# State-space mixer, convolution modules and gated feed-forward layers over 1024 tokens

A Trainium2 kernel in Tile, and a series of changes to it. Each change is traced through the code, then its result is given.

The kernel holds a 1024-wide residual stream for 1024 tokens as two blocks of 512 columns and sends both through a state-space mixer, convolution modules, feed-forward layers and a final norm. Work is cut into `Unit` objects; `run` arranges them in the list `q`, and `emit` calls them in that order, issuing weight loads ahead of use. For the projections, TensorE multiplies operands split into float32r high and low parts, while ScalarE, VectorE and GpSimd do activations, elementwise work and splitting. Most SBUF working tiles come from the `big`, `half` and `small` slot lists and PSUM banks from `bank`, which cycles through the sets named by `banks`. All semaphores are generated from the program order of the reads and writes of each tile.

## The inputs

The reference program's inputs, by name, type and shape:

~~~text
x: float32 [1, 1024, 1024]
ssm_norm: float32 [1, 1024]
ssm_w_in: float32 [1, 1024, 5152]
ssm_conv_w: float32 [1, 4, 3072]
ssm_conv_b: float32 [1, 3072]
ssm_dt_bias: float32 [1, 32]
ssm_a_log: float32 [1, 32]
ssm_d: float32 [1, 32]
ssm_gate_norm: float32 [1, 2048]
ssm_w_out: float32 [1, 2048, 1024]
cv_norm: float32 [1, 1024]
cv_w_pw1: float32 [1, 1024, 2048]
cv_b_pw1: float32 [1, 2048]
cv_dw_w: float32 [1, 31, 1024]
cv_dw_b: float32 [1, 1024]
cv_ln_g: float32 [1, 1024]
cv_ln_b: float32 [1, 1024]
cv_w_pw2: float32 [1, 1024, 1024]
cv_b_pw2: float32 [1, 1024]
ffn_norm: float32 [2, 1024]
ffn_w_gate: float32 [2, 1024, 2816]
ffn_w_up: float32 [2, 1024, 2816]
ffn_w_down: float32 [2, 2816, 1024]
final_norm: float32 [1024]
~~~

## The kernel

This version passes the check below. Parts that the changes do not touch are left out, as marked.

~~~python
from collections import deque
from contextlib import ExitStack
import concourse.bass as bass
import concourse.tile as tile
from concourse import mybir
from concourse.masks import make_identity
F32 = mybir.dt.float32
F32R = mybir.dt.float32r
AF = mybir.ActivationFunctionType
ALU = mybir.AluOpType
AX = mybir.AxisListType
PSUM = bass.MemoryType.PSUM
P = 128
L = 1024
D = 1024
T = 512
KD = D // P
NG = 4
NZ = T // P
DFF = 2816
NF = DFF // P
EPS = 1e-5
_PAR = [("ssm_norm", 8), ("conv_w", 96), ("conv_b", 24), ("gate", 16), ("dskip", 16),
        ("cv_norm", 8), ("b_pw1", 16), ("dw_w", 248), ("dw_b", 8), ("ln_g", 8), ("ln_b", 8),
        ("b_pw2", 8), ("ffn_norm", 16), ("final", 8), ("a_log", 32), ("dt_bias", 1)]
PAR_OFF = {}
# ... lines 27 to 30 left out
PAR_N = _o
NBIG = 17
NHALF = 3
NSMALL = 6
AHEAD = 1
BOOST = 60
NR = 2
HALO = 30
TW = HALO + T
HT = T // 2
MM = 0.2315
MH = 0.119
class Slots:
    def __init__(self, pool, prefix, n, shape):
        self.pool, self.prefix, self.shape = pool, prefix, shape
        self.free = deque(range(n))
        self.own = {}
        self.cnt = 0
    def new(self, name, dt=F32):
        assert self.free, [x[2] for x in self.own.values()]
        i = self.free.popleft()
        self.cnt += 1
        t = self.pool.tile(self.shape, dt, tag=f"{self.prefix}{i}", name=f"{name}_{self.prefix}{self.cnt}")
        self.own[id(t)] = (i, t, name)
        return t
    def drop(self, *ts):
        for t in ts:
            i = self.own.pop(id(t))[0]
            self.free.append(i)
class Unit:
    def __init__(self, run, load=None, t=0.0, pre=()):
        self.run, self.load, self.t, self.pre, self.then = run, load, t, pre, None
def weave(main, fill):
    out, n, m, j = [], len(main), len(fill), 0
    for i, f in enumerate(main):
        out.append(f)
        want = (i + 1) * m // n
        out += fill[j:want]
        j = want
    return out
def put(q, *at):
    out = []
    for i in range(len(q) + 1):
        for k, units in at:
            if (k if k >= 0 else len(q) + k) == i:
                out += units
        out += q[i:i + 1]
    return out
def at(units, places):
    return [(p, units[i:i + 1] if i < len(places) - 1 else units[i:]) for i, p in enumerate(places)]
class Trunk:
    def __init__(self, ctx, tc, io):
        self.tc, self.nc, self.io = tc, tc.nc, io
        self.cp = ctx.enter_context(tc.tile_pool(name="cp", bufs=1))
        self.wp = ctx.enter_context(tc.tile_pool(name="wp", bufs=1))
        self.ps = ctx.enter_context(tc.tile_pool(name="ps", bufs=1, space=PSUM))
        self.banks(mm=(0, 1, 2, 3), ss=(4, 5, 6, 7))
        self.big = Slots(self.cp, "b", NBIG, [P, 4, T])
        self.half = Slots(self.cp, "x", NHALF, [P, 4, HT])
        self.small = Slots(self.cp, "s", NSMALL, [P, T])
        self.n = 0
        self.weng = None
    def nm(self, s):
        self.n += 1
        return f"{s}_{self.n}"
    def banks(self, **use):
        self.use, self.turn = use, dict.fromkeys(use, 0)
    def bank(self, tag):
        if tag not in self.use:
            tag = "all" if "all" in self.use else "mm"
        i = self.use[tag][self.turn[tag] % len(self.use[tag])]
        self.turn[tag] += 1
        return self.ps.tile([P, T], F32, tag=f"p{i}", name=self.nm(f"p{i}"))
    def bank2(self):
        return self.bank("all")
    def consts(self):
        nc, cp = self.nc, self.cp
        self.c_sf, self.c_sr = self.big.new("sf"), self.big.new("sr", F32R)
        ff, fr = (x.rearrange("p a t -> p (a t)") for x in (self.c_sf, self.c_sr))
        self.le, self.cw, self.gh, self.ea = ff[:, :P], ff[:, P:P + 120], ff[:, 256:272], ff[:, 272:304]
        self.dtns = [ff[:, 304 + 128 * i:432 + 128 * i] for i in range(2)]
        self.dtk = ff[:, 560:944].rearrange("p (i c) -> p i c", c=128)
        self.raws = [ff[:, 944 + 516 * i:944 + 516 * i + T + 3] for i in range(2)]
        self.gtr, self.sel = fr[:, :P], fr[:, P:P + 512].rearrange("p (q c) -> p q c", c=64)
        self.er = fr[:, 640:1664].rearrange("p (i t) -> p i t", t=T)
        self.dtr = fr[:, 1664:1920].rearrange("p (i c) -> p i c", c=128)
        self.ndt = self.nraw = 0
        self.par = cp.tile([P, PAR_N], F32, name="par")
        nc.sync.dma_start(self.par, self.io["par"])
        self.ident = cp.tile([P, P], F32, name="ident")
        make_identity(nc, self.ident)
        tmp = self.small.new("fill")
        one, gt = tmp[:, :P], tmp[:, P:2 * P]
        nc.gpsimd.memset(one, 1.0)
        self.onesr = cp.tile([P, P], F32R, name="onesr")
        nc.vector.tensor_copy(self.onesr, one)
        self.ones = self.onesr.bitcast(F32)
        nc.gpsimd.affine_select(out=self.le, in_=one, pattern=[[1, P]], compare_op=ALU.is_ge,
                                fill=0.0, base=0, channel_multiplier=-1)
        nc.gpsimd.affine_select(out=gt, in_=one, pattern=[[-1, P]], compare_op=ALU.is_gt,
                                fill=0.0, base=0, channel_multiplier=1)
        nc.vector.tensor_copy(self.gtr, gt)
        self.small.drop(tmp)
    def selects(self):
        nc = self.nc
        tmp = self.small.new("selo")
        selo = tmp.rearrange("h (q c) -> h q c", c=64)
        nc.gpsimd.memset(selo, 1.0)
        for g in range(NG):
            s = selo[32 * g:32 * g + 8]
            nc.gpsimd.affine_select(out=s, in_=s, pattern=[[1, 8], [0, 64]], compare_op=ALU.is_equal,
                                    fill=0.0, base=0, channel_multiplier=-1)
        nc.vector.tensor_copy(self.sel, selo)
        self.small.drop(tmp)
    def halves(self):
        nc, cp = self.nc, self.cp
        o = PAR_OFF["conv_w"]
        nc.vector.tensor_scalar(self.cw, self.par[:, o:o + 120], 0.5, None, op0=ALU.mult)
        self.spare = cp.tile([P, 1], F32, name="spare")
        self.halo = cp.tile([P, 8, HALO], F32, name="halo")
        o = PAR_OFF["gate"]
        nc.vector.tensor_scalar(self.gh, self.par[:, o:o + 16], 0.5, None, op0=ALU.mult)
    def warm(self, n):
        acc = self.bank("mm")
        for _ in range(n):
            self.nc.tensor.matmul(acc[:, :P], self.ones, self.ones, start=True, stop=True)
    def pcol(self, name, i, n=1):
        o = PAR_OFF[name] + i
        return self.par[:, o:o + n]
    def split(self, hi, lo, src, eng=None):
        self.nc.scalar.activation(hi, src, AF.Copy)
        (eng or self.nc.vector).tensor_tensor(lo, src, hi.bitcast(F32), ALU.subtract)
    def weight(self, src, kk, cols=P, into=None):
        nc = self.nc
        st = self.wp.tile([P, 8, P], F32, tag="wst", bufs=2, name=self.nm("wst"))
        stv = st.rearrange("p k c -> p (k c)")[:, :kk * cols].rearrange("p (k c) -> p k c", c=cols)
        nc.sync.dma_start(stv, src)
        out = []
        for k0 in range(0, kk, 4):
            n = min(4, kk - k0)
            if into is None:
                hi = self.wp.tile([P, 4, P], F32R, tag="whi", bufs=4, name=self.nm("whi"))
                lo = self.wp.tile([P, 4, P], F32R, tag="wlo", bufs=4, name=self.nm("wlo"))
            else:
                hi, lo = (into[:, i + k0 // 4].rearrange("p (k c) -> p k c", c=P) for i in (0, 2))
            self.split(hi[:, :n, :cols], lo[:, :n, :cols], stv[:, k0:k0 + n], self.weng)
            out += [(hi[:, k, :cols], lo[:, k, :cols]) for k in range(n)]
        return out
    def gemm(self, acc, w, rhs):
        n, tot = 0, 3 * len(w)
        for (wh, wl), (xh, xl) in zip(w, rhs):
            for a, b in ((wl, xh), (wh, xl), (wh, xh)):
                self.nc.tensor.matmul(acc, a, b, start=n == 0, stop=n == tot - 1)
                n += 1
    def sq_add(self, key, x, pool=False, add=None):
        nc = self.nc
        w = x.shape[-1]
        def square(to):
            if pool:
                nc.gpsimd.tensor_tensor(to, x, x, ALU.mult)
            else:
                nc.scalar.activation(to, x, AF.Square)
# ... lines 193 to 201 left out
    def sqrt_table(self, s):
        self.nc.scalar.activation(self.spare, s[:, :1], AF.Sqrt)
    def rstd_a(self, key, n, tag="ss", nz=NZ):
# ... lines 205 to 210 left out
        w = self.cp.tile([P, 16], F32, tag="stat", bufs=3, name=self.nm("stat"))
# ... lines 212 to 218 left out
        rh = self.cp.tile([P, NZ], F32R, tag="rh", bufs=3, name=self.nm("rh"))[:, :nz]
# ... lines 220 to 226 left out
        return dg
    def rstd_b(self, dg, tag="ss", nz=NZ):
        bc = self.bank(tag)[:, :nz * P]
        for k, d in enumerate(dg):
            self.nc.tensor.matmul(bc, self.onesr, d[:, :nz * P], start=k == 0, stop=k == 1)
        self.small.drop(*dg)
        return bc
    def hv(self, b):
        return [self.h[b][d // 4][:, d % 4] for d in range(KD)]
    def norm_u(self, b, gname, g0=0, keep=None, pool=(), whole=False):
        nc = self.nc
        st = {}
        def first():
            st["dg"] = self.rstd_a(("h", b), D)
        def second(d0):
            if d0 == 0:
                st["bc"] = self.rstd_b(st["dg"])
                if keep is not None:
                    nc.scalar.activation(keep, st["bc"], AF.Copy)
                if b in self.UB:
                    self.big.drop(*self.UB.pop(b))
                self.U[b], self.UB[b] = [], []
                if whole:
                    self.RU[b] = [self.big.new("ru"), self.big.new("ru")]
            bigs = self.UB[b]
            for d in range(d0, d0 + 2):
                if d % 4 == 0:
                    bigs += [self.big.new("uhi", F32R), self.big.new("ulo", F32R)]
                hi, lo = bigs[-2][:, d % 4], bigs[-1][:, d % 4]
                t = self.RU[b][d // 4][:, d % 4] if whole else self.small.new("un")
                nc.vector.scalar_tensor_tensor(t, self.hv(b)[d], self.pcol(gname, g0 + d), st["bc"],
                                               op0=ALU.mult, op1=ALU.mult)
                self.split(hi, lo, t, nc.gpsimd if d in pool else None)
                if not whole:
                    self.small.drop(t)
                self.U[b].append((hi, lo))
        return [Unit(first)] + [Unit(lambda d=d: second(d)) for d in range(0, KD, 2)]
# ... lines 264 to 276 left out
    def drop_u(self, b):
        return Unit(lambda: self.big.drop(*self.UB.pop(b)))
    def load_x(self, b):
        for q in range(2):
            t = self.cp.tile([P, 4, T], F32, name=f"h{b}{q}")
            self.h[b].append(t)
            for j in range(4):
                self.nc.sync.dma_start(t[:, j], self.io["xT"][4 * q + j, :, b * T:(b + 1) * T])
    def x_sums(self, b):
        for x in self.hv(b):
            self.sq_add(("h", b), x, True, self.nc.gpsimd)
    def mixer_setup(self):
        nc = self.nc
        b = self.big
        self.c_am = b.new("am", F32R)
        self.c_em = b.new("em")
        self.c_xd = b.new("xd")
        self.c_H = b.new("H")
        self.c_bc = b.new("bct")
        self.c_ms = b.new("ms")
        self.mix_bigs = [self.c_sf, self.c_sr, self.c_am, self.c_em, self.c_xd, self.c_H, self.c_bc, self.c_ms]
        self.EM = [self.c_em[:, 0], self.c_em[:, 1], self.c_ms[:, 3]]
        self.EB = self.c_em[:, 2:4].rearrange("p a (j z l) -> p (a j) z l", z=2, l=P)
        self.XDT = [self.c_xd[:, 0], self.c_xd[:, 1]]
        self.XDD = [self.c_xd[:, 2], self.c_xd[:, 3]]
        self.CBM, self.BTOK, self.HT = (self.c_ms[:, i] for i in range(3))
        self.nE = self.nA = 0
        self.carry = self.cp.tile([P, 24, 3], F32, name="carry")
        self.XS, self.SZ, self.YN = {}, {}, {}
    def dt_path(self, b, u=None, fac=None):
        st = {}
        def load():
            st["w"] = self.weight(self.io["w_dt"], 8, 32)
        def gemm():
            st["acc"] = self.bank("mm")
            self.gemm(st["acc"][:32], st["w"], self.U[b] if u is None else u)
        return [Unit(gemm, load), Unit(lambda: self.dt_pre(b, st["acc"], fac)), Unit(lambda: self.dt_post(b))]
    def dt_pre(self, b, acc, fac):
# ... lines 315 to 332 left out
        ts(m, v, 0.0, None, op0=ALU.max)
        stt(e, m, -2.0, v, op0=ALU.mult, op1=ALU.add)
        nc.scalar.activation(e, e, AF.Exp)
        ts(t, e, 2.0, None, op0=ALU.add)
        nc.vector.reciprocal(t, t)
        tt(t, t, e, ALU.mult)
        tt(t2, t, t, ALU.mult)
        ts(p, t2, 1.0 / 15, None, op0=ALU.mult)
        for c in (13, 11, 9, 7, 5, 3):
            stt(p, p, 1.0 / c, t2, op0=ALU.add, op1=ALU.mult)
        stt(p, p, 1.0, t, op0=ALU.add, op1=ALU.mult)
        stt(dt, p, 2.0, m, op0=ALU.mult, op1=ALU.add)
        self.small.drop(sa, sb)
    def dt_post(self, b):
        nc, dt = self.nc, self.dtn
        tt, stt = nc.vector.tensor_tensor, nc.vector.scalar_tensor_tensor
        k, ar, ea = self.dtk, self.dtr, self.ea
        a, dd, et = (k[:, i] for i in range(3))
        nc.scalar.activation(ea, self.pcol("a_log", 0, 32), AF.Exp)
        stt(a.rearrange("p (z h) -> p z h", h=32), dt.rearrange("p (z h) -> p z h", h=32), -1.0,
            ea.unsqueeze(1).to_broadcast([P, NZ, 32]), op0=ALU.mult, op1=ALU.mult)
        nc.scalar.activation(ar[:, 0], a, AF.Copy)
        tt(ar[:, 1], a, ar[:, 0].bitcast(F32), ALU.subtract)
        q = self.bank("ss")
        nc.tensor.matmul(q[:, :128], self.gtr.bitcast(F32), a, start=True, stop=True)
        nc.tensor.matmul(q[:, 128:256], self.ones, a, start=True, stop=True)
        nc.scalar.activation(dd, q[:, :128], AF.Exp)
        tt(dd, dd, dt, ALU.mult)
        nc.scalar.activation(et, q[:, 128:256], AF.Exp)
        z3 = lambda x: x.rearrange("p (z h) -> p z h", h=32)
        self.dt, self.dd, self.et = z3(dt), z3(dd), z3(et)
        ap = self.small.new("apad")
        apz = ap.rearrange("p (z g h) -> p z g h", z=NZ, h=32)
        nc.gpsimd.memset(ap, 0.0)
        nc.gpsimd.tensor_copy(apz[:, :, :, :8], a.rearrange("p (z g h) -> p z g h", z=NZ, h=8))
        ac = self.bank("ss")
        for z in range(NZ):
            nc.tensor.matmul(ac[:, z * P:(z + 1) * P], ap[:, z * P:(z + 1) * P], self.le, start=True, stop=True)
        self.small.drop(ap)
        e = self.small.new("eacs")
        nc.scalar.activation(e, ac, AF.Exp)
        self.split(self.er[:, 0], self.er[:, 1], e)
        self.small.drop(e)
        self.ah, self.al = z3(ar[:, 0].bitcast(F32)), z3(ar[:, 1].bitcast(F32))
    def conv4(self, b, c, acc, dst, fac=None):
        nc = self.nc
        raw = self.raws[self.nraw % 2]
        self.nraw += 1
        if b == 0:
            nc.gpsimd.memset(raw[:, :3], 0.0)
        else:
            nc.gpsimd.tensor_copy(raw[:, :3], self.carry[:, c])
        if fac is None:
            nc.scalar.activation(raw[:, 3:], acc, AF.Copy)
        else:
            nc.vector.tensor_tensor(raw[:, 3:], acc, fac, ALU.mult)
        if b == 0:
            nc.gpsimd.tensor_copy(self.carry[:, c], raw[:, T:])
        v = self.small.new("v")
        w = lambda k: self.cw[:, 4 * c + k:4 * c + k + 1]
        nc.scalar.activation(v, raw[:, 3:], AF.Identity, scale=w(3), bias=self.cw[:, 96 + c:97 + c])
        for k in (2, 1, 0):
            nc.vector.scalar_tensor_tensor(v, raw[:, k:k + T], w(k), v, op0=ALU.mult, op1=ALU.add)
        nc.scalar.activation(dst, v, AF.Tanh)
        nc.vector.scalar_tensor_tensor(dst, dst, 1.0, v, op0=ALU.add, op1=ALU.mult)
        self.small.drop(v)
    def in_proj(self, i, u=None, fac=None):
        b, g = divmod(i, NG)
        par = i % 2
        W = {}
        def load(n):
            W[n] = self.weight(self.io["w_in"][10 * g + n], 8)
        def gemm(n):
            W["acc", n] = self.bank("mm")
            self.gemm(W["acc", n], W.pop(n), self.U[b] if u is None or n >= NR else u)
        def run(n):
            if ("acc", n) not in W:
# ... lines 410 to 428 left out
    def ssd(self, i):
# ... lines 430 to 432 left out
        BT, CT = self.c_bc[:, par], self.c_bc[:, 2 + par]
        H = self.c_H[:, g]
        zs = lambda z: slice(z * P, (z + 1) * P)
        hs = slice(8 * g, 8 * g + 8)
        st = {}
        tt = nc.vector.tensor_tensor
        r4 = lambda x: x.rearrange("p (j l) -> p j l", l=P)
        r8 = lambda x: x.rearrange("p (h q) -> p h q", q=64)
        head = lambda x, z: x[:, z, hs].unsqueeze(2).to_broadcast([P, 8, 64])
        first = lambda z: b == 0 and z == 0
        last = lambda z: b == 1 and z == NZ - 1
        def prep():
            cb = self.bank("ss")
            for z in range(NZ):
                nc.tensor.matmul(cb[:, zs(z)], BT[:, zs(z)], CT[:, zs(z)], start=True, stop=True)
            tt(r4(self.CBM), r4(cb), self.le.unsqueeze(1).to_broadcast([P, NZ, P]), ALU.mult)
            bt = self.bank("ss")
            for z in range(NZ):
                nc.tensor.transpose(bt[:, zs(z)], BT[:, zs(z)], self.ident)
            nc.scalar.activation(self.BTOK, bt, AF.Copy)
        def A(z):
            for q in range(2):
                amh, aml = self.c_am[:, self.nA % 2], self.c_am[:, 2 + self.nA % 2]
                self.nA += 1
                h4 = slice(8 * g + 4 * q, 8 * g + 4 * q + 4)
                lb = self.le.unsqueeze(1).to_broadcast([P, 4, P])
                nc.gpsimd.tensor_tensor(r4(amh), lb, self.ah[:, z, h4].unsqueeze(2).to_broadcast([P, 4, P]), ALU.mult)
                for k in range(4):
                    h = 8 * g + 4 * q + k
                    nc.scalar.activation(aml[:, zs(k)], self.le, AF.Copy, scale=self.al[:, z, h:h + 1])
                st["am", z, q] = (amh, aml)
            xt = self.bank("ss")
            for j in range(4):
                nc.tensor.transpose(xt[:, zs(j)], self.XS[i][:, j, zs(z)], self.ident)
            tt(r8(self.XDT[z % 2]), r8(xt), head(self.dt, z), ALU.mult)
            if not last(z):
                tt(r8(self.XDD[z % 2]), r8(xt), head(self.dd, z), ALU.mult)
        def B(z):
            for q in range(2):
                amh, aml = st.pop(("am", z, q))
                sg = self.bank("ss")
                nc.tensor.matmul(sg, self.gtr, aml, start=True, stop=False)
                nc.tensor.matmul(sg, self.gtr, amh, start=False, stop=True)
                E = self.EM[self.nE % 3]
                self.nE += 1
                nc.scalar.activation(E, sg, AF.Exp)
                tt(r4(E), r4(E), self.CBM[:, zs(z)].unsqueeze(1).to_broadcast([P, 4, P]), ALU.mult)
                st["m", z, q] = E
        def decay(z):
            w = slice(z * P, (z + 2) * P)
            for a in range(2):
                eb = self.bank("ss")
                for j in range(2):
                    gp = slice(32 * g, 32 * g + 8)
                    lt = self.sel.rearrange("p q c -> p (q c)")[gp, zs(2 * a + j)]
                    o = eb[:, 2 * P * j:2 * P * (j + 1)]
                    nc.tensor.matmul(o, lt, self.er[gp, 1, w], start=True, stop=False)
                    nc.tensor.matmul(o, lt, self.er[gp, 0, w], start=False, stop=True)
                nc.scalar.activation(self.c_em[:, 2 + a], eb, AF.Copy)
        def C(z):
            XS, SZ = self.XS[i], self.SZ[i]
            EB = self.EB[:, :, z % 2]
            if not first(z):
                O = self.bank("ss")
                for j in range(4):
                    nc.tensor.matmul(O[:, zs(j)], H[:, zs(j)], CT[:, zs(z)], start=True, stop=True)
                tt(EB, EB, r4(O), ALU.mult)
            Y = self.bank("ss")
            for q in range(2):
                E = st.pop(("m", z, q))
                for r in range(4):
                    hh = 4 * q + r
                    po = 64 * (hh % 2)
                    nc.tensor.matmul(Y[po:po + 64, zs(hh // 2)], self.XDT[z % 2][:, hh * 64:(hh + 1) * 64],
                                     E[:, zs(r)], start=True, stop=True)
            if not last(z):
                S = self.bank("ss")
                nc.tensor.matmul(S, self.BTOK[:, zs(z)], self.XDD[z % 2], start=True, stop=True)
                if first(z):
                    nc.scalar.activation(H, S, AF.Copy)
                else:
                    nc.gpsimd.tensor_tensor(r8(self.HT), r8(H), head(self.et, z), ALU.mult)
                    tt(H, self.HT, S, ALU.add)
            if not first(z):
                tt(EB, EB, r4(Y), ALU.add)
            for j in range(4):
                src = Y[:, zs(j)] if first(z) else EB[:, j]
                nc.vector.scalar_tensor_tensor(EB[:, j], XS[:, j, zs(z)], self.pcol("dskip", 4 * g + j), src,
                                               op0=ALU.mult, op1=ALU.add)
            tt(SZ[:, :, zs(z)], SZ[:, :, zs(z)], EB, ALU.mult)
            if z == 0:
                self.sums["g", i] = self.small.new("gsum")
            sq = self.small.new("gsq")
            nc.scalar.activation(r4(sq), SZ[:, :, zs(z)], AF.Square, scale=0.5)
            nc.vector.tensor_reduce(self.sums["g", i][:, zs(z)], sq.rearrange("p (j l) -> p l j", l=P),
                                    axis=AX.X, op=ALU.add)
            self.small.drop(sq)
        def t1():
            self.big.drop(self.XS.pop(i))
            st["dg"] = self.rstd_a(("g", i), 512)
        def t2():
            SZ = self.SZ.pop(i)
            bc = self.rstd_b(st["dg"])
            yh, yl = self.big.new("yh", F32R), self.big.new("yl", F32R)
            for j in range(4):
                nc.vector.scalar_tensor_tensor(SZ[:, j], SZ[:, j], self.gh[:, 4 * g + j:4 * g + j + 1], bc,
                                               op0=ALU.mult, op1=ALU.mult)
                self.split(yh[:, j], yl[:, j], SZ[:, j])
            self.big.drop(SZ)
            self.YN[i] = (yh, yl)
        steps = [prep, lambda: A(0), lambda: (B(0), decay(0)), lambda: A(1)]
        for z in range(NZ):
            steps.append(lambda z=z: (C(z), decay(2)) if z == 1 else C(z))
            if z + 1 < NZ:
                steps.append(lambda z=z: B(z + 1))
            if z + 2 < NZ:
                steps.append(lambda z=z: A(z + 2))
        return [Unit(f) for f in steps + [t1, t2]]
    def w_out(self, i):
        b, g = divmod(i, NG)
        W = {}
        def load(d):
            W[d] = self.weight(self.io["w_out"][8 * g + d], 4)
        def run(d):
            yh, yl = self.YN[i]
            acc = self.bank("mm")
            self.gemm(acc, W.pop(d), [(yh[:, j], yl[:, j]) for j in range(4)])
            h = self.hv(b)[d]
            self.nc.vector.tensor_tensor(h, h, acc, ALU.add)
# ... lines 562 to 566 left out
    def sums_u(self, b):
        nc = self.nc
        tt, stt = nc.vector.tensor_tensor, nc.vector.scalar_tensor_tensor
        lo, hi = slice(HT, T), slice(0, HT)
        f32 = lambda x: x.bitcast(F32)
        def join(q):
            if q == 0:
                self.RU[b] = [self.big.new("ru"), self.big.new("ru")]
            h, l = self.UB[b][2 * q:2 * q + 2]
            for j in (slice(0, 2), slice(2, 4)):
                tt(self.RU[b][q][:, j], f32(h[:, j]), f32(l[:, j]), ALU.add)
        def keep(name, x):
            t = self.big.new("tu", F32R)
            v = t.rearrange("p a (x y) -> p (a x) y", y=HT)
            self.split(v[:, :4], v[:, 4:], x)
            self.TU[b][name] = [(v[:, k], v[:, 4 + k]) for k in range(4)]
            self.TB[b].append(t)
        def first():
            r0, r1 = self.RU[b]
            self.TU[b], self.TB[b] = {}, []
            tt(r0[:, :, lo], r0[:, :, lo], r0[:, :, hi], ALU.subtract)
            tt(r0[:, :, hi], r0[:, :, hi], r1[:, :, hi], ALU.subtract)
            stt(r1[:, :, hi], r0[:, :, lo], -1.0, r1[:, :, hi], op0=ALU.mult, op1=ALU.subtract)
            keep("t2", r1[:, :, hi])
        def second():
            r0, r1 = self.RU[b]
            keep("n3", r0[:, :, hi])
            tt(r1[:, :, lo], r1[:, :, lo], r1[:, :, hi], ALU.add)
            keep("t4", r1[:, :, lo])
            self.big.drop(r1)
        def last():
            r0, (uh, ul) = self.RU.pop(b)[0], self.UB[b][:2]
            self.split(uh[:, :, hi], ul[:, :, hi], r0[:, :, lo])
            self.big.drop(r0)
            for name, k0, c in (("b11", 0, lo), ("t1", 0, hi), ("b21", 4, lo), ("b22", 4, hi)):
                self.TU[b][name] = [(h[:, c], l[:, c]) for h, l in self.U[b][k0:k0 + 4]]
        return [Unit(lambda q=q: join(q)) for q in range(2) if b not in self.whole] + [
            Unit(first), Unit(second), Unit(last)]
    def seven(self, b, src, done):
        nc = self.nc
        W, A = {}, {}
        tt, add, sub = nc.vector.tensor_tensor, ALU.add, ALU.subtract
        def fetch():
            W["q"] = self.big.new("wq")
            nc.sync.dma_start(W["q"], src.rearrange("p a k c -> p a (k c)"))
        def sums():
            q, s = W["q"], self.big.new("ws")
            W["s"] = s
            tt(s[:, 1:3], q[:, 0:4:3], q[:, 2:3].to_broadcast([P, 2, T]), add)
            tt(s[:, 0], q[:, 0], s[:, 2], add)
            tt(s[:, 3], q[:, 1], s[:, 0], add)
        def pair(n0, n1, x, last):
            w = self.big.new("wh", F32R)
            self.split(w[:, 0:2], w[:, 2:4], x)
            for i, n in enumerate((n0, n1)):
                W[n] = [tuple(w[:, i + o, k * P:(k + 1) * P] for o in (0, 2)) for k in range(4)]
            W["big", last] = w
        def wa():
            pair("a11", "a12", W["q"][:, 0:2], "a12")
        def wb():
            pair("s2", "s3", W["s"][:, 0:2], "s3")
            hi = self.wp.tile([P, 4, P], F32R, tag="whi", bufs=4, name=self.nm("whi"))
            lo = self.wp.tile([P, 4, P], F32R, tag="wlo", bufs=4, name=self.nm("wlo"))
            flat = lambda x: x.rearrange("p k c -> p (k c)")
            self.split(flat(hi), flat(lo), W["q"][:, 3])
            W["a22"] = [(hi[:, k], lo[:, k]) for k in range(4)]
            self.big.drop(W.pop("q"))
        def wc():
            pair("s1", "s4", W["s"][:, 2:4], "s4")
            self.big.drop(W.pop("s"))
        def product(wn, un, to, more=False):
            n = 0
            for (wh, wl), (xh, xl) in zip(W.pop(wn), self.TU[b][un]):
                for x, y in ((wl, xh), (wh, xl), (wh, xh)):
                    nc.tensor.matmul(to, x, y, start=n == 0 and not more, stop=n == 11, skip_group_check=True)
                    n += 1
            if ("big", wn) in W:
                self.big.drop(W.pop(("big", wn)))
        def p1():
            a, c = self.bank("gs"), self.bank("gs")
            A["a"], A["e"], A["c"] = a[:, :HT], c[:, :HT], c[:, HT:]
            product("a11", "b11", A["a"])
            A["s"] = self.small.new("vw")
            A["v"], A["u"] = A["s"][:, :HT], A["s"][:, HT:]
            nc.scalar.activation(A["v"], A["a"], AF.Copy)
        def p2():
            product("a12", "b21", A["e"])
            A["x"] = self.half.new("hx")
            tt(A["x"][:, 1], A["v"], A["e"], add)
        def p6():
            product("s2", "t2", A["a"], True)
            nc.scalar.activation(A["u"], A["a"], AF.Copy)
        def p7():
            product("s3", "n3", A["c"])
        def p5():
            product("s1", "t1", A["a"], True)
            nc.scalar.activation(A["v"], A["a"], AF.Copy)
            tt(A["x"][:, 2], A["c"], A["v"], sub)
        def p3():
            product("s4", "b22", A["a"], True)
            done(A["a"], (A["x"],))
        def p4():
            product("a22", "t4", A["c"], True)
            tt(A["x"][:, 3], A["c"], A["u"], sub)
            self.small.drop(A.pop("s"))
            done(None, (A["x"],))
        t = 12 * MH
        return {1: Unit(p1, t=t, pre=((12, fetch), (4.5, wa))), 2: Unit(p2, t=t),
                6: Unit(p6, t=t, pre=((9, sums), (4.5, wb))), 7: Unit(p7, t=t),
                5: Unit(p5, t=t, pre=((4.5, wc),)), 3: Unit(p3, t=t), 4: Unit(p4, t=t)}
    def ffn(self, l, f0, nf, blocks, done=(), halves=False, fast=False):
        nc = self.nc
        hid, W = {b: [] for b in blocks}, {}
        def hl(b, f):
            t = hid[b][f // 2]
            return t[:, f % 2], t[:, 2 + f % 2]
        def load_gu(f, s):
            p, m = divmod(f0 + f, 2)
            W[f, s] = self.weight(self.io["w_gu"][l, p, s, :, 2 * m:2 * m + 2].rearrange("p a k c -> p (a k) c"), 8)
# ... lines 686 to 700 left out
        def gate(f, quarter, rest):
            x = W["x", f] = rest[0]
            if quarter is not None:
                nc.scalar.activation(x[:, 0], quarter, AF.Silu)
            else:
                nc.scalar.activation(x[:, 1:], x[:, 1:], AF.Silu)
# ... lines 707 to 717 left out
        def load_dn(d):
            keep = self.big.new("wdn", F32R) if halves else None
            W["d", d] = self.weight(self.io["w_dn"][l, d, :, f0:f0 + nf], nf, into=keep)
        def dn(d, c, part):
            w = W["d", d]
            if d == 1 and done:
# ... lines 724 to 742 left out
    def chain(self, *parts):
        out = list(parts[0][0])
        for (_, dn), nxt in zip(parts, parts[1:] + (None,)):
            out += nxt[0][:2] + dn + nxt[0][2:] if nxt else dn
        return out
    def chain7(self, *parts, free, hold, lag=4, gap=2):
        first, parts = (parts[:1], parts[1:]) if not isinstance(parts[0][0][0], dict) else ((), parts)
        seq = [(u, None) for u in first[0][0]] if first else []
# ... lines 751 to 780 left out
    def cin(self, j):
        return self.ci[j // 3].rearrange("p a t -> p (a t)")[:, j % 3 * TW:(j % 3 + 1) * TW]
    def pw1(self, b):
        nc = self.nc
        W = {}
        def load(j, s):
            W[j, s] = self.weight(self.io["w_pw1"][j, :, s], 8)
# ... lines 788 to 833 left out
    def cnorm(self, b):
# ... lines 835 to 837 left out
        def total():
            s = st["s"] = self.small.new("msum")
            c = cs()
            nc.vector.tensor_tensor(s, c[0], c[1], ALU.add)
            for x in c[2:]:
                nc.vector.tensor_tensor(s, s, x, ALU.add)
        def center(j0):
# ... lines 845 to 848 left out
            for c in cs()[j0:j0 + 4]:
                nc.vector.scalar_tensor_tensor(c, st["mu"], -1.0 / D, c, op0=ALU.mult, op1=ALU.add)
                self.sq_add(("c", b), c)
        def first():
            st["dg"] = self.rstd_a(("c", b), D)
        def second(j0):
# ... lines 855 to 871 left out
    def pw2(self, b):
        nc = self.nc
        W = {}
        def load(d):
            W[d] = self.weight(self.io["w_pw2"][d], 8)
        def run(d):
            acc = self.bank2()
            self.gemm(acc, W.pop(d), self.LU[b])
            h = self.hv(b)[d]
            nc.vector.scalar_tensor_tensor(h, acc, self.pcol("b_pw2", d), h, op0=ALU.add, op1=ALU.add)
            self.sq_add(("h", b), h)
            if d == KD - 1:
                self.big.drop(*self.LB[b])
        return [Unit(lambda d=d: run(d), lambda d=d: load(d), 24 * MM) for d in range(KD)]
    def final(self, b, part=()):
        nc = self.nc
        st = {}
        n = T // 2 if part else T
        t0 = part[0] if part else 0
        def first():
            st["dg"] = self.rstd_a(("h", b) + part, D, nz=n // P)
        def second():
            bc = self.rstd_b(st["dg"], nz=n // P)
            for d in range(KD):
                h = self.hv(b)[d][:, t0:t0 + n]
                nc.vector.scalar_tensor_tensor(h, h, self.pcol("final", d), bc, op0=ALU.mult, op1=ALU.mult)
                nc.sync.dma_start(self.io["yT"][d, :, b * T + t0:b * T + t0 + n], h)
        return [Unit(first), Unit(second)]
    def run(self):
        nc = self.nc
        self.h = {0: [], 1: []}
        self.U, self.UB, self.TU, self.TB, self.RU, self.sums, self.LU, self.LB = ({} for _ in range(8))
        self.whole = set()
        self.ci, self.co = [], {0: [], 1: []}
        call = lambda f, *a: Unit(lambda: f(*a))
        self.consts()
        self.mixer_setup()
        fac = self.small.new("fac")
        raw = []
        dt = self.dt_path(0, raw, fac)
        early, ip = self.in_proj(0, raw, fac)
        dt[0].load()
        self.load_x(0)
        self.warm(10)
        early[0].load()
        u, rb = self.raw_u(0, "ssm_norm")
        self.halves()
        raw += u
        nu = self.norm_u(0, "ssm_norm", 0, fac, (0, 1, 3, 5, 7))
        dt[0].load = early[0].load = None
        q = dt[:1] + nu + early + [call(lambda: self.big.drop(*rb))] + dt[1:] + [call(self.selects)] + ip[:NR]
        q += [call(lambda: self.small.drop(fac))] + ip[NR:]
        q += [call(self.load_x, 1)]
        for i in range(8):
            wo = self.w_out(i - 1) if i else []
            post = []
            if i == 3:
                dtp = self.dt_path(1)
                ip = self.in_proj(4)
                n1 = self.norm_u(1, "ssm_norm")
                fill = [self.drop_u(0)] + put(wo, *at(n1, (0, 2, 3, 4, 6))) + dtp[:1] + ip[:1] + dtp[1:2] + ip[1:]
                post = dtp[2:]
            elif i < 7:
                ip = self.in_proj(i + 1)
                fill = ([call(self.x_sums, 1)] if i == 2 else []) + ip[:3] + wo + ip[3:]
            else:
                ag, ad = self.ffn(0, 18, 4, [0])
                fill = [self.drop_u(1)] + put(wo, *at(self.norm_u(0, "ffn_norm"), (2, 4, 5, 6, 8))) + ag[:6]
            q += weave(self.ssd(i), fill) + post
        q += [Unit(lambda: self.big.drop(*self.mix_bigs)), call(self.phase, 8)]
        fast = lambda *a, **k: self.ffn(*a, fast=True, **k)
        su = self.sums_u(0)
        q += ag[6:] + put(weave(self.w_out(7), ad), *at(su, (1, 3, 5, 8, 16)))
        n1 = self.norm_u(1, "ffn_norm")
        c = self.chain7(fast(0, 0, 6, [0]), fast(0, 6, 6, [0]), fast(0, 12, 4, [0]), fast(0, 16, 2, [0], [0]), free=0, hold=5)
        q += [call(self.phase7)] + put(c, *at(n1, (-11, -9, -7, -5, -3))) + [call(self.phase, 8)]
        n0 = self.norm_u(0, "cv_norm")
        p1, cv = self.pw1(0), self.conv31(0, 1000)
        c = self.chain(self.ffn(0, 8, 7, [1]), self.ffn(0, 15, 7, [1]))
        q += put(c[:2], *at(n0, (0, 1))) + [call(self.phase, 6, nc.gpsimd)]
        for j in range(8):
            q += p1[2 * j:2 * j + 2] + (cv[j:j + 1] if j < 4 else [])
        ln, p2 = self.cnorm(0), self.pw2(0)
        q += cv[4:] + put(c[2:], *at(ln, (-10, -9, -8, -6, -4, -3, -2, -1)))
        q += [call(self.phase, 8)]
        q += put(p2, *at(self.sums_u(1), (2, 3, 4, 5, 6)))
        n0 = self.norm_u(0, "ffn_norm", 8)
        c = self.chain7(fast(0, 0, 6, [1]), fast(0, 6, 2, [1], [1]), free=1, hold=6)
        q += [call(self.phase7)] + put(c, *at(n0, (-13, -11, -9, -7, -5))) + [call(self.phase, 8)]
        n1 = self.norm_u(1, "cv_norm")
        p1, cv = self.pw1(1), self.conv31(1, 1200)
        c = self.chain(self.ffn(1, 0, 7, [0]), self.ffn(1, 7, 7, [0]))
        q += put(c[:2], *at(n1, (0, 1))) + [call(self.phase, 6, nc.gpsimd)]
        for j in range(8):
            q += p1[2 * j:2 * j + 2] + (cv[j:j + 1] if j < 4 else [])
        ln, p2 = self.cnorm(1), self.pw2(1)
        q += cv[4:] + put(c[2:], *at(ln, (-10, -9, -8, -6, -4, -3, -2, -1)))
        q += [call(self.phase, 8)]
        self.whole = {1}
        q += put(p2, *at(self.sums_u(0), (2, 3, 4, 5, 6)))
        n1 = self.norm_u(1, "ffn_norm", 8, whole=True)
        c = self.chain7(fast(1, 14, 6, [0]), fast(1, 20, 2, [0], [0]), free=0, hold=5)
        q += [call(self.phase7)] + put(c, *at(n1, (-13, -11, -9, -7, -5)))
        f0, f1, f2 = self.final(0), self.final(1, (0,)), self.final(1, (HT,))
        c = self.chain7(self.ffn(1, 0, 2, [1]), fast(1, 2, 6, [1]), fast(1, 8, 6, [1]), fast(1, 14, 4, [1]),
                        fast(1, 18, 4, [1], [1], True), free=1, hold=4)
        q += put(c, *at(self.sums_u(1), (1, 2, 4)), (2, f0[:1]), (3, f0[1:]), (-7, f1[:1]), (-5, f1[1:])) + f2
        self.emit(q)
    def phase7(self):
        self.banks(gs=(0, 1, 2, 3), ss=(4,), all=(5, 6, 7))
        self.weng = None
    def phase(self, n, weng=None):
        self.banks(all=tuple(range(n)), cv=tuple(range(n, 8)))
        self.weng = weng
    def emit(self, q):
        loads = [k for k, u in enumerate(q) if u.load]
        done = 0
        begin, early = 0.0, []
        for k, u in enumerate(q):
            early += [(begin - lead, fn) for lead, fn in u.pre]
            u.begin = begin
            begin += u.t
        early.sort(key=lambda x: x[0])
        def ahead(fn):
            keep = self.tc.cur_priority
            self.tc.cur_priority = keep - BOOST
            fn()
            self.tc.cur_priority = keep + (self.tc.cur_priority - keep + BOOST)
        for k, u in enumerate(q):
            while early and early[0][0] <= u.begin + 1e-6:
                ahead(early.pop(0)[1])
            while done < len(loads) and (loads[done] <= k or (sum(1 for x in loads[:done] if x >= k) < 1 + AHEAD
                                                              and q[loads[done]].begin < u.begin + 14)):
                ahead(q[loads[done]].load)
                done += 1
            u.run()
            if u.then:
                u.then()
def build(nc, tc, io):
    with ExitStack() as ctx:
        Trunk(ctx, tc, io).run()
def layout(inputs):
# ... lines 1014 to 1016 left out
    def tiles(w, k):
        return w.reshape(k, P, -1, P).transpose(2, 1, 0, 3)
    pieces = {
# ... lines 1020 to 1034 left out
        "dt_bias": np.tile(f["ssm_dt_bias"][0], 4).reshape(P, 1),
# ... lines 1036 to 1054 left out
def kernel(**inputs):
# ... lines 1056 to 1060 left out
    for name, a in arrays.items():
        io[name] = nc.dram_tensor(name, a.shape, mybir.dt.from_np(a.dtype), kind="ExternalInput").ap()
    io["yT"] = nc.dram_tensor("yT", (KD, P, L), F32, kind="ExternalOutput").ap()
# ... lines 1064 to 1068 left out
~~~

## The check

Each version is built for the chip and then run in the instruction-level simulator with its race detector on. The run must end, and the outputs must be finite and agree with the reference within bounds. A version can fail by a data race (a PSUM bank conflict among them), a semaphore race, a deadlock, NaN or inf, wrong values, a read of memory that it has not written, or a refusal by the build. The simulator fills memory that was never written with NaN and refuses most reads of bytes that still belong to an earlier tile. Tile gives a tile its slot at its first write; tiles of one tag take their slots in the order in which the code first writes them, while other ready work may be reordered; a deadlock over slots is found when the kernel is built.

## Change 1, to the kernel above

~~~diff
--- before.py
+++ after.py
@@ -8,7 +8,6 @@
 F32R = mybir.dt.float32r
 AF = mybir.ActivationFunctionType
 ALU = mybir.AluOpType
-AX = mybir.AxisListType
 PSUM = bass.MemoryType.PSUM
 P = 128
 L = 1024
@@ -112,8 +111,9 @@
         self.dtk = ff[:, 560:944].rearrange("p (i c) -> p i c", c=128)
         self.raws = [ff[:, 944 + 516 * i:944 + 516 * i + T + 3] for i in range(2)]
         self.gtr, self.sel = fr[:, :P], fr[:, P:P + 512].rearrange("p (q c) -> p q c", c=64)
-        self.er = fr[:, 640:1664].rearrange("p (i t) -> p i t", t=T)
-        self.dtr = fr[:, 1664:1920].rearrange("p (i c) -> p i c", c=128)
+        self.er = fr[:, 640:1152]
+        self.dtr = fr[:, 1152:1408].rearrange("p (i c) -> p i c", c=128)
+        self.part = ff[:, 1976:1978]
         self.ndt = self.nraw = 0
         self.par = cp.tile([P, PAR_N], F32, name="par")
         nc.sync.dma_start(self.par, self.io["par"])
@@ -133,15 +133,21 @@
         self.small.drop(tmp)
     def selects(self):
         nc = self.nc
-        tmp = self.small.new("selo")
-        selo = tmp.rearrange("h (q c) -> h q c", c=64)
-        nc.gpsimd.memset(selo, 1.0)
-        for g in range(NG):
-            s = selo[32 * g:32 * g + 8]
-            nc.gpsimd.affine_select(out=s, in_=s, pattern=[[1, 8], [0, 64]], compare_op=ALU.is_equal,
-                                    fill=0.0, base=0, channel_multiplier=-1)
-        nc.vector.tensor_copy(self.sel, selo)
-        self.small.drop(tmp)
+        tmp = [self.small.new("selo"), self.small.new("selp")]
+        nc.gpsimd.memset(self.part, 1.0)
+        for k, t in enumerate(tmp):
+            selo = t.rearrange("h (q c) -> h q c", c=64)
+            nc.gpsimd.memset(t, 1.0)
+            for g in range(NG):
+                s = selo[32 * g:32 * g + 16]
+                nc.gpsimd.affine_select(out=s, in_=s, pattern=[[1, 8], [0, 64]], compare_op=ALU.is_equal,
+                                        fill=0.0, base=8 * k, channel_multiplier=-1)
+                m = self.part[32 * g:32 * g + 16, k:k + 1]
+                nc.gpsimd.affine_select(out=m, in_=m, pattern=[[0, 1]], compare_op=ALU.is_ge,
+                                        fill=0.0, base=-8 * k + 7 * (1 - k), channel_multiplier=2 * k - 1)
+        nc.vector.tensor_tensor(self.sel, tmp[0].rearrange("h (q c) -> h q c", c=64),
+                                tmp[1].rearrange("h (q c) -> h q c", c=64), ALU.add)
+        self.small.drop(*tmp)
     def halves(self):
         nc, cp = self.nc, self.cp
         o = PAR_OFF["conv_w"]
@@ -364,15 +370,20 @@
         ap = self.small.new("apad")
         apz = ap.rearrange("p (z g h) -> p z g h", z=NZ, h=32)
         nc.gpsimd.memset(ap, 0.0)
-        nc.gpsimd.tensor_copy(apz[:, :, :, :8], a.rearrange("p (z g h) -> p z g h", z=NZ, h=8))
+        for k in range(2):
+            nc.gpsimd.tensor_copy(apz[:, :, :, 8 * k:8 * k + 8], a.rearrange("p (z g h) -> p z g h", z=NZ, h=8))
         ac = self.bank("ss")
         for z in range(NZ):
             nc.tensor.matmul(ac[:, z * P:(z + 1) * P], ap[:, z * P:(z + 1) * P], self.le, start=True, stop=True)
         self.small.drop(ap)
         e = self.small.new("eacs")
         nc.scalar.activation(e, ac, AF.Exp)
-        self.split(self.er[:, 0], self.er[:, 1], e)
-        self.small.drop(e)
+        x = self.small.new("ehi", F32R)
+        nc.scalar.activation(x, e, AF.Copy)
+        tt(e, e, x.bitcast(F32), ALU.subtract)
+        nc.vector.tensor_scalar(e, e, self.part[:, 1:2], None, op0=ALU.mult)
+        stt(self.er, x.bitcast(F32), self.part[:, 0:1], e, op0=ALU.mult, op1=ALU.add)
+        self.small.drop(e, x)
         self.ah, self.al = z3(ar[:, 0].bitcast(F32)), z3(ar[:, 1].bitcast(F32))
     def conv4(self, b, c, acc, dst, fac=None):
         nc = self.nc
@@ -464,6 +475,9 @@
             xt = self.bank("ss")
             for j in range(4):
                 nc.tensor.transpose(xt[:, zs(j)], self.XS[i][:, j, zs(z)], self.ident)
+            for j in range(4):
+                x = self.XS[i][:, j, zs(z)]
+                nc.scalar.activation(x, x, AF.Copy, scale=self.pcol("dskip", 4 * g + j))
             tt(r8(self.XDT[z % 2]), r8(xt), head(self.dt, z), ALU.mult)
             if not last(z):
                 tt(r8(self.XDD[z % 2]), r8(xt), head(self.dd, z), ALU.mult)
@@ -483,11 +497,9 @@
             for a in range(2):
                 eb = self.bank("ss")
                 for j in range(2):
-                    gp = slice(32 * g, 32 * g + 8)
+                    gp = slice(32 * g, 32 * g + 16)
                     lt = self.sel.rearrange("p q c -> p (q c)")[gp, zs(2 * a + j)]
-                    o = eb[:, 2 * P * j:2 * P * (j + 1)]
-                    nc.tensor.matmul(o, lt, self.er[gp, 1, w], start=True, stop=False)
-                    nc.tensor.matmul(o, lt, self.er[gp, 0, w], start=False, stop=True)
+                    nc.tensor.matmul(eb[:, 2 * P * j:2 * P * (j + 1)], lt, self.er[gp, w], start=True, stop=True)
                 nc.scalar.activation(self.c_em[:, 2 + a], eb, AF.Copy)
         def C(z):
             XS, SZ = self.XS[i], self.SZ[i]
@@ -515,17 +527,14 @@
                     tt(H, self.HT, S, ALU.add)
             if not first(z):
                 tt(EB, EB, r4(Y), ALU.add)
-            for j in range(4):
-                src = Y[:, zs(j)] if first(z) else EB[:, j]
-                nc.vector.scalar_tensor_tensor(EB[:, j], XS[:, j, zs(z)], self.pcol("dskip", 4 * g + j), src,
-                                               op0=ALU.mult, op1=ALU.add)
+            tt(EB, r4(Y) if first(z) else EB, XS[:, :, zs(z)], ALU.add)
             tt(SZ[:, :, zs(z)], SZ[:, :, zs(z)], EB, ALU.mult)
             if z == 0:
                 self.sums["g", i] = self.small.new("gsum")
             sq = self.small.new("gsq")
             nc.scalar.activation(r4(sq), SZ[:, :, zs(z)], AF.Square, scale=0.5)
-            nc.vector.tensor_reduce(self.sums["g", i][:, zs(z)], sq.rearrange("p (j l) -> p l j", l=P),
-                                    axis=AX.X, op=ALU.add)
+            tt(sq[:, :2 * P], sq[:, :2 * P], sq[:, 2 * P:], ALU.add)
+            tt(self.sums["g", i][:, zs(z)], sq[:, :P], sq[:, P:2 * P], ALU.add)
             self.small.drop(sq)
         def t1():
             self.big.drop(self.XS.pop(i))
@@ -919,7 +928,7 @@
         raw += u
         nu = self.norm_u(0, "ssm_norm", 0, fac, (0, 1, 3, 5, 7))
         dt[0].load = early[0].load = None
-        q = dt[:1] + nu + early + [call(lambda: self.big.drop(*rb))] + dt[1:] + [call(self.selects)] + ip[:NR]
+        q = dt[:1] + nu + early + [call(lambda: self.big.drop(*rb))] + [call(self.selects)] + dt[1:] + ip[:NR]
         q += [call(lambda: self.small.drop(fac))] + ip[NR:]
         q += [call(self.load_x, 1)]
         for i in range(8):
~~~

The change stacks the high and low halves of `self.er` in sixteen rows per group with masks in `self.part`, scales `XS` by `dskip` inside `A`, replaces `tensor_reduce` with adds, and runs `selects` earlier. Two things are to be checked: whether `self.part` and `self.sel` place each half in the rows that `decay` sums, and whether each `XS` slice is scaled only after its transposes and before `C` adds it.

For `self.part`, k = 0 tests 7 - p >= 0 and k = 1 tests p - 8 >= 0, so column 0 is one in rows 0 to 7 of each sixteen and column 1 in rows 8 to 15. The two `selo` masks test 8k - p + q == 0, and in those sixteen rows their sum is one only at q = p mod 8.

The two copies into `apz` give rows h and 8 + h the same exponent, so `self.er` holds the high half in row h and the low half in row 8 + h. One matmul over the sixteen rows of `gp` adds both. `selects` and `dt_post` now hold two `small` tiles at once, as `dt_pre` does with `sa` and `sb`. `selects` runs before `dt[1:]`, and columns 1976:1978 lie past `raws`, which ends at 1975.

In `A(z)` four transposes read `XS[i][:, j, zs(z)]` before the activations scale those slices in place, so each write waits for its read. `XDT` and `XDD` use the unscaled `xt`. The steps put A(0) and A(1) before C(0), A(2) before C(1) and A(3) before C(2), each once, and both branches of `C` add the scaled slice once.

Verdict: it passes the check.

Result: the version passed the check.

## Change 2, on top of change 1

~~~diff
--- before.py
+++ after.py
@@ -914,6 +914,7 @@
         self.ci, self.co = [], {0: [], 1: []}
         call = lambda f, *a: Unit(lambda: f(*a))
         self.consts()
+        self.selects()
         self.mixer_setup()
         fac = self.small.new("fac")
         raw = []
@@ -928,7 +929,7 @@
         raw += u
         nu = self.norm_u(0, "ssm_norm", 0, fac, (0, 1, 3, 5, 7))
         dt[0].load = early[0].load = None
-        q = dt[:1] + nu + early + [call(lambda: self.big.drop(*rb))] + [call(self.selects)] + dt[1:] + ip[:NR]
+        q = dt[:1] + nu + early + [call(lambda: self.big.drop(*rb))] + dt[1:] + ip[:NR]
         q += [call(lambda: self.small.drop(fac))] + ip[NR:]
         q += [call(self.load_x, 1)]
         for i in range(8):
~~~

The change calls `selects` directly after `consts`, ahead of `mixer_setup`, and removes its unit from the queue `q`. Two things are to be checked: whether `self.sel` and `self.part` keep their values in `c_sr` and `c_sf` until `decay` and `dt_post` read them, and whether the shifted order of `small` slots leaves every later tile a slot that can be released in time.

`consts` binds `self.part` to columns 1976:1978 of `c_sf` and `self.sel` to columns 128:640 of `c_sr` before `selects` is called. In `c_sr` the neighbours are `gtr`, up to 128, and `er`, from 640; in `c_sf` the second of `raws` ends at 944 + 516 + 515 = 1975. No other view covers these columns, and both tiles are dropped only with `mix_bigs`, after the last `ssd` unit. The direct call precedes `self.emit(q)`, so every read in `dt_post` and `decay` follows the writes in program order and waits for them.

`fill` takes slot 0 of six and returns it; `selo` and `selp` take 1 and 2 and return them. `free` is then 3, 4, 5, 0, 1, 2, and `fac` takes 3. No later point has more live `small` tiles than in the version it starts from.

`self.small.drop(*tmp)` stands after the add that reads both tiles, so a successor on slot 1 or 2 waits only for earlier code. `selects` takes no PSUM bank, so the bank turns are unchanged.

Verdict: it passes the check.

Result: the version passed the check.

## Change 3, on top of change 1

~~~diff
--- before.py
+++ after.py
@@ -8,6 +8,7 @@
 F32R = mybir.dt.float32r
 AF = mybir.ActivationFunctionType
 ALU = mybir.AluOpType
+AX = mybir.AxisListType
 PSUM = bass.MemoryType.PSUM
 P = 128
 L = 1024
@@ -928,7 +929,7 @@
         raw += u
         nu = self.norm_u(0, "ssm_norm", 0, fac, (0, 1, 3, 5, 7))
         dt[0].load = early[0].load = None
-        q = dt[:1] + nu + early + [call(lambda: self.big.drop(*rb))] + [call(self.selects)] + dt[1:] + ip[:NR]
+        q = dt[:1] + nu + early + [call(lambda: self.big.drop(*rb))] + dt[1:] + [call(self.selects)] + ip[:NR]
         q += [call(lambda: self.small.drop(fac))] + ip[NR:]
         q += [call(self.load_x, 1)]
         for i in range(8):
~~~

The change moves the `selects` unit from before `dt[1:]` to after it in the queue `q`, and defines the alias `AX` again. Two things are to be checked: whether `self.part` is written before `dt_post` of block 0 reads it to form `self.er`, and whether `self.sel` is written before the first `decay` uses it as a matmul operand.

The list `dt` holds the gemm unit, `dt_pre` and `dt_post`, so `dt[1:]` ends with `dt_post`, and `emit` calls the units of `q` in order. `dt_post` of block 0 therefore issues `nc.vector.tensor_scalar(e, e, self.part[:, 1:2], None, op0=ALU.mult)` before `selects` has issued anything. The printed writers of `self.part` are the memset and the `affine_select` calls inside `selects`. The view is columns 1976:1978 of `c_sf`, and the view below it, the second of `raws`, ends at 944 + 516 + 515 = 1975.

Dependencies follow program order, so this read gets no edge to a writer; the memset that comes later is instead held behind it. The multiply takes its per-partition scalar from bytes of `c_sf` that nothing has written.

`self.sel` is written by the same unit, which still precedes `ip[:NR]` and every unit of `ssd(0)`, so the first `decay` finds it ready. The mask read comes first and fails; on a chip, leftover bytes would scale the low halves in `self.er`.

Verdict: it reads memory that it has not written, or goes out of bounds.

Result: the version read memory that it had not written, or went out of bounds.

~~~text
RuntimeError: Attempt to read data for sbuf tensor sf_b1_64 (id: 6) accessed memory that's uninitialized
~~~
